# A two-layer trunk of FFNs and three-branch mixers with final normalisation

A Trainium2 kernel in Tile, and a series of changes to it. Each change is traced through the code, then its result is given.

The kernel keeps a 256-token, 1024-wide activation in `xs` and runs the phases f1, m and f2 for each of two layers. `Emit` streams weight units from HBM into four "raw" slots, and ScalarE and VectorE split each unit into a float32r high part and low part, three slots of each. TensorE forms three products per pair and accumulates them in the "mm" PSUM banks. Transposes, activations and the mixer's three branches run as generator tasks that `tick` interleaves with the matmuls, over shared slots such as "k4" and "k2". The waits between engines and the waits for slots follow from the tile accesses, and the last FFN phase normalises each row and stores `out`.

## The inputs

The reference program's inputs, by name, type and shape:

~~~text
x: float32 [1, 256, 1024]
ffn1_norm: float32 [2, 1024]
ffn1_w_in: float32 [2, 1024, 4096]
ffn1_w_out: float32 [2, 2048, 1024]
mix_norm: float32 [2, 1024]
w_in: float32 [2, 1024, 7636]
b_gate: float32 [2, 3072]
b_forget: float32 [2, 8]
conv_w: float32 [2, 4, 1536]
a_log: float32 [2, 4]
dt_bias: float32 [2, 4]
delta_norm: float32 [2, 128]
w_branch_a: float32 [2, 512, 1024]
w_branch_b: float32 [2, 512, 1024]
w_branch_c: float32 [2, 512, 1024]
w_out: float32 [2, 1024, 1024]
ffn2_norm: float32 [2, 1024]
ffn2_w_in: float32 [2, 1024, 4096]
ffn2_w_out: float32 [2, 2048, 1024]
final_norm: float32 [1024]
~~~

## The kernel

This version passes the check below. Parts that the changes do not touch are left out, as marked.

~~~python
from contextlib import ExitStack
import numpy as np
import concourse.bass as bass
import concourse.tile as tile
from concourse import mybir
from concourse._compat import with_exitstack
F32 = mybir.dt.float32
F32R = mybir.dt.float32r
AF = mybir.ActivationFunctionType
OP = mybir.AluOpType
AX = mybir.AxisListType
P = 128
D = 1024
T = 256
KD = D // P
DEPTH = 2
FFN = 2 * D
BW = D // 2
CD = 128
EPS = 1e-6
L2_EPS = 1e-6
NEG = -1e30
GONE = -3e38
TOPK = T // 4
UK = 2
UN = 512
SCOLS = 468
S_IQ, S_IK, S_AK, S_AV, S_IW, S_BF, S_CB, S_CA = 0, 256, 320, 384, 448, 452, 460, 464
LEVELS = (16,)
C_ID, C_TRI, C_MASK, C_MASKT, C_LVL = 0, 128, 384, 640, 768
C_ROPE = C_LVL + 128 * len(LEVELS)
C_SEL = C_ROPE + 32
C_D16 = C_SEL + 10
C_O16 = C_D16 + 128
C_E16 = C_O16 + 128
N_CONST = C_E16 + 16
P_NORM, P_CONV = 0, 24
N_PAR = 72
R_DN, R_ALOG, R_DT, R_BF = 0, 128, 132, 136
N_ROW = 144
LOG1P = [1.0 / (2 * i + 1) for i in range(9)]
CP = 0.5
K2 = 6
K4 = 21
GB = 4
CADD = 3
SEQ = (("g", 0), ("g", 1), ("b", 0), ("g", 2), ("b", 1), ("b", 2))
PACE = 0.9
OFF = 1000
EOFF = 1000
GD = 3.0
LIM = 3.0
class Engine:
    def __init__(self, emit, engine, fixed, per):
        self.emit, self.engine, self.fixed, self.per, self.t = emit, engine, fixed, per, 0.0
    def __getattr__(self, name):
        f = getattr(self.engine, name)
        def call(*args, **kw):
            aps = [a for a in (*args, *kw.values()) if hasattr(a, "shape")]
            n = max(int(np.prod(a.shape[1:])) for a in aps)
            per = self.per
            if kw.get("op") == OP.pow:
                per = 0.17
            e = self.emit
# ... lines 65 to 71 left out
class Emit:
    def __init__(self, tc, raw_pool, hl_pool, units, n_raw, n_hl):
        self.nc, self.tc = tc.nc, tc
        nc = tc.nc
        self.raw_pool, self.hl_pool = raw_pool, hl_pool
        self.units, self.n_raw, self.n_hl = units, n_raw, n_hl
        self.t = self.fin = self.chain = 0.0
        self.last = None
        self.limit = LIM
        self.V = Engine(self, nc.vector, 0.07, 0.00104)
        self.S = Engine(self, nc.scalar, 0.1, 0.00083)
        self.G = Engine(self, nc.gpsimd, 0.1, 0.0022)
        self.tasks = []
        self.raw, self.parts = {}, {}
        self.dma_i = self.split_i = self.used = 0
    @staticmethod
    def cuts(i):
        return [slice(k, k + 1) for k in range(UK)] if i == 0 else [slice(0, UK)]
    def issue_dma(self):
        i = self.dma_i
        if i < len(self.units):
            ap, n = self.units[i]
            r = self.raw_pool.tile([P, UK, UN], F32, name=f"raw{i}", tag="raw")
            for k in self.cuts(i):
                self.nc.sync.dma_start(r[:, k, :n], ap[:, k])
            self.raw[i] = r
            self.dma_i += 1
    def split(self):
        i = self.split_i
        if i >= len(self.units):
            return
        n = self.units[i][1]
        r = self.raw.pop(i)
        hi = self.hl_pool.tile([P, UK, UN], F32R, name=f"hi{i}", tag="hi")
        lo = self.hl_pool.tile([P, UK, UN], F32R, name=f"lo{i}", tag="lo")
        with self.tc.high_priority(offset=OFF):
            for k in self.cuts(i):
                self.S.activation(hi[:, k, :n], r[:, k, :n], AF.Copy)
                self.V.tensor_tensor(lo[:, k, :n], r[:, k, :n], hi.bitcast(F32)[:, k, :n], op=OP.subtract)
        self.parts[i] = (hi, lo)
        self.split_i += 1
        self.issue_dma()
    def next_unit(self):
        while self.split_i < min(self.used + self.n_hl, len(self.units)):
            self.split()
        self.used += 1
        return self.parts.pop(self.used - 1)
    def mm(self, out, lhsT, rhs, start=True, stop=True, cost=0.218):
        self.nc.tensor.matmul(out, lhsT, rhs, start=start, stop=stop, skip_group_check=True)
        self.t += cost
    def tr(self, out, in_, ident):
        self.nc.tensor.transpose(out, in_, ident)
        self.t += 0.11
    def add(self, gen, rank=0, pace=PACE):
        task = [self.t, gen, self.t, rank, pace]
        self.tasks.append(task)
        self.tasks.sort(key=lambda a: a[3])
        return task
    def run(self, gen):
        task = self.add(gen)
        self.step(task)
        return task
    def step(self, task):
        self.fin, self.chain, self.last = self.t, self.t, None
        try:
            d = next(task[1]) or 0.0
            task[2] = max(task[2], self.fin + 0.25) + d
            task[0] = self.t + task[4] * max(task[2] - self.t, 0.0)
        except StopIteration:
            self.tasks = [a for a in self.tasks if a is not task]
    def live(self, task):
        return any(a is task for a in self.tasks)
    def tick(self):
        for task in list(self.tasks):
            if max(self.V.t, self.S.t) > self.t + self.limit:
                return
            if task[0] <= self.t and self.live(task):
                self.step(task)
    def finish(self, task):
        while self.live(task):
            self.step(task)
    def finish_all(self):
        while self.tasks:
            self.step(min(self.tasks, key=lambda a: a[0]))
@with_exitstack
def trunk_kernel(ctx: ExitStack, tc: tile.TileContext, x, consts, par, rows, bgate, fnorm,
                 wf1i, wf1o, wf2i, wf2o, wmx, wms, wbr, wmo, out, phases=None, dbg=None):
    nc = tc.nc
    if phases is None:
        phases = [(p, l) for l in range(DEPTH) for p in ("f1", "m", "f2")]
    cp = ctx.enter_context(tc.tile_pool(name="cp", bufs=1))
    rawp = ctx.enter_context(tc.tile_pool(name="rawp", bufs=4))
    hlp = ctx.enter_context(tc.tile_pool(name="hlp", bufs=3))
    wk = ctx.enter_context(tc.tile_pool(name="wk", bufs=2))
    dp = ctx.enter_context(tc.tile_pool(name="dp", bufs=2, space=bass.MemoryType.DRAM))
    ps = ctx.enter_context(tc.tile_pool(name="ps", bufs=4, space=bass.MemoryType.PSUM))
    pa = ctx.enter_context(tc.tile_pool(name="pa", bufs=2, space=bass.MemoryType.PSUM))
    pc = ctx.enter_context(tc.tile_pool(name="pc", bufs=2, space=bass.MemoryType.PSUM))
    units = []
    for p, l in phases:
        if p == "m":
            for c in (0, 1, 2, "s", 3, 7, 4, 5, 6, *SEQ):
                if c == "s":
                    units += [(wms[l, u], SCOLS) for u in range(4)]
                elif isinstance(c, tuple) and c[0] == "g":
                    units += [(wmx[l, 8 + 2 * c[1] + n, u], UN) for n in range(2) for u in range(4)]
                elif isinstance(c, tuple):
                    units += [(wbr[l, c[1], n, u], UN) for n in range(2) for u in range(2)]
                else:
                    units += [(wmx[l, c, u], UN) for u in range(4)]
            units += [(wmo[l, n, u], UN) for h in range(2) for n in range(2) for u in (2 * h, 2 * h + 1)]
        else:
            wi, wo = (wf1i, wf1o) if p == "f1" else (wf2i, wf2o)
            units += [(wi[l, c, u], UN) for c in range(8) for u in range(4)]
            units += [(wo[l, c, u], UN) for c in range(2) for u in range(8)]
    E = Emit(tc, rawp, hlp, units, 4, 3)
    V, S, G = E.V, E.S, E.G
    ident = cp.tile([P, P], F32, name="ident")
    nc.sync.dma_start(ident, consts[:, C_ID:C_ID + P])
    xs = cp.tile([P, 2, D], F32, name="xs")
    prm = cp.tile([P, DEPTH, N_PAR], F32, name="prm")
    for n in range(2):
        for tb in range(2):
            nc.sync.dma_start(xs[:, tb, n * 512:(n + 1) * 512], x[tb, :, n * 512:(n + 1) * 512])
        if n == 0:
            nc.sync.dma_start(prm, par)
        E.issue_dma()
        E.issue_dma()
    cst = cp.tile([P, N_CONST], F32, name="cst")
    nc.sync.dma_start(cst, consts)
    row = cp.tile([P, DEPTH, N_ROW], F32, name="row")
    nc.sync.dma_start(row, bass.AP(tensor=rows.tensor, offset=rows.offset,
                                   ap=[[0, P], [N_ROW, DEPTH], [1, N_ROW]]))
    tri1 = cst[:, C_TRI:C_TRI + 2 * P]
    ones = cst[:, C_TRI + P:C_TRI + 2 * P]
    mask = cst[:, C_MASK:C_MASK + 2 * P]
    maskT = cst[:, C_MASKT:C_MASKT + P]
    mhalf = cp.tile([P, 8], F32, name="mhalf")
    V.memset(mhalf, -0.5)
    phalf = cp.tile([P, 8], F32, name="phalf")
    V.memset(phalf, 0.5)
    has_m = any(p == "m" for p, _ in phases)
    if has_m:
        ohr = cp.tile([P, 8], F32R, name="ohr")
        V.tensor_copy(ohr, cst[:, C_SEL + 2:C_SEL + 10])
    def k4(name, dt=F32):
        return wk.tile([P, 1024], dt, name=name, tag="k4", bufs=K4)
    def ktiles(name, n):
        return [v3(k4(name, F32R), 4) for _ in range(n)]
    def kt(s, k, n=1):
        return s[k // 4][:, k % 4, :] if n == 1 else s[k // 4][:, k % 4:k % 4 + n, :]
    def kt32(s, k, n=1):
        a = s[k // 4].bitcast(F32)
        return a[:, k % 4, :] if n == 1 else a[:, k % 4:k % 4 + n, :]
    def v3(t, a):
        return t.rearrange("p (a b) -> p a b", a=a)
    def sumsq(ssq, n):
        for tb in range(2):
            sq = wk.tile([P, 512], F32, name="sq", tag="k2", bufs=K2)
            S.activation(sq, xs[:, tb, n * 512:(n + 1) * 512], AF.Square,
                                 accum_out=ssq[:, tb, n:n + 1])
    def rms(ssq):
        r = wk.tile([P, 2], F32, name="rstd", tag="rstd", bufs=2)
        V.tensor_tensor(r, ssq[:, :, 0], ssq[:, :, 1], op=OP.add)
        V.tensor_scalar(r, r, 1.0 / D, EPS, op0=OP.mult, op1=OP.add)
        G.tensor_tensor(out=r, in0=r, in1=mhalf[:, :2], op=OP.pow)
        return r
    def x_half(nrm, n, xh, xl, ssq):
        sumsq(ssq, n)
        yield
        for j in range(2):
            pt = (pa if j else pc).tile([P, 2, T], F32, name="xt", tag="s")
            for i in range(2):
                k = 4 * n + 2 * j + i
                for tb in range(2):
                    E.tr(pt[:, i, tb * P:(tb + 1) * P], xs[:, tb, k * P:(k + 1) * P], ident)
            for i in range(2):
                k = 4 * n + 2 * j + i
                gain = nrm[:, k:k + 1]
                S.activation(kt(xh, k), pt[:, i, :], AF.Identity, scale=gain)
                V.scalar_tensor_tensor(kt(xl, k), pt[:, i, :], gain, kt32(xh, k),
                                               op0=OP.mult, op1=OP.subtract)
    def new_xt():
        xh, xl = ktiles("xh", 2), ktiles("xl", 2)
        ssq = wk.tile([P, 2, 2], F32, name="ssq", tag="ssq", bufs=2)
        return xh, xl, ssq
    def form_a(pt, sh, sl, ks, wh, wl, n, first, last, tbs=(0, 1)):
        for tb in tbs:
            t0 = tb * P
            for i in range(UK):
                k = ks + i
                a, b = first and i == 0, last and i == UK - 1
                E.mm(pt[tb][:, :n], kt(sh, k)[:, t0:t0 + P], wh[:, i, :n], a, False, 0.216)
                E.mm(pt[tb][:, :n], kt(sh, k)[:, t0:t0 + P], wl[:, i, :n], False, False, 0.216)
                E.mm(pt[tb][:, :n], kt(sl, k)[:, t0:t0 + P], wh[:, i, :n], False, b, 0.216)
                E.tick()
    def form_b(pt, sh, sl, ks, wh, wl, first, last):
        for m in range(4):
            o = pt[m // 2][:, (m % 2) * T:(m % 2 + 1) * T]
            m0 = m * P
            for i in range(UK):
                k = ks + i
                a, b = first and i == 0 and m % 2 == 0, last and i == UK - 1
                E.mm(o, wh[:, i, m0:m0 + P], kt(sh, k), a, False, 0.109)
                E.mm(o, wh[:, i, m0:m0 + P], kt(sl, k), False, False, 0.109)
                E.mm(o, wl[:, i, m0:m0 + P], kt(sh, k), False, b, 0.109)
            E.tick()
    def banks(name):
        return [ps.tile([P, 512], F32, name=name, tag="mm") for _ in range(2)]
    def gemm(sh, sl, form, n=UN, need=()):
        pt = banks("pt")
        for u in range(KD // UK):
            wh, wl = E.next_unit()
            for uu, task in need:
                if uu == u:
                    E.finish(task)
            if form == "a":
                form_a(pt, sh, sl, u * UK, wh, wl, n, u == 0, u == KD // UK - 1)
            else:
                form_b(pt, sh, sl, u * UK, wh, wl, u == 0, u == KD // UK - 1)
        return pt
    def ffn_act(pt, c, rs, hh, hl):
        h = []
        for tb in range(2):
            th = wk.tile([P, T], F32, name="th", tag="k1", bufs=5)
            S.activation(th, pt[tb][:, :T], AF.Tanh, scale=rs[:, 2 + tb:3 + tb])
            a = wk.tile([P, T], F32, name="ha", tag="k1", bufs=5)
            V.scalar_tensor_tensor(a, th, 1.0, pt[tb][:, :T], op0=OP.add, op1=OP.mult)
            b = wk.tile([P, T], F32, name="hb", tag="k1", bufs=5)
# ... lines 301 to 303 left out
        tp = (pa if c % 2 else pc).tile([P, 2, T], F32, name="hT", tag="s")
        for i in range(2):
            for tb in range(2):
                E.tr(tp[:, i, tb * P:(tb + 1) * P], h[tb][:, i * P:(i + 1) * P], ident)
        S.activation(kt(hh, 2 * c, 2), tp, AF.Copy)
        V.tensor_tensor(kt(hl, 2 * c, 2), tp, kt32(hh, 2 * c, 2), op=OP.subtract)
    def norm_gain(i, l):
        return prm[:, l, P_NORM + 8 * i:P_NORM + 8 * (i + 1)]
    def next_norm(pi):
        if pi + 1 < len(phases):
            p, l = phases[pi + 1]
            return norm_gain({"f1": 0, "m": 1, "f2": 2}[p], l)
        return None
    fin = {}
    def finish_first():
        fin["ss"] = tiny("fss", 8)
        fin["g"] = []
        for n in range(2):
            g = k2("gf")
            nc.sync.dma_start(g, bass.AP(tensor=fnorm.tensor, offset=fnorm.offset + n * 512, ap=[[0, P], [1, 512]]))
            fin["g"].append(g)
        fin["xg"] = k4("xg")
        for tb in range(2):
            xn = xs[:, tb, 0:512]
            S.activation(k2("sq"), xn, AF.Square, accum_out=fin["ss"][:, 4 * tb:4 * tb + 1])
            V.tensor_tensor(fin["xg"][:, tb * 512:(tb + 1) * 512], xn, fin["g"][0], op=OP.mult)
    def finish(tb, pt):
        ss = lambda i: fin["ss"][:, 4 * tb + i:4 * tb + i + 1]
        for j in range(2):
            c = slice(j * T, (j + 1) * T)
            xn = xs[:, tb, 512 + j * T:512 + (j + 1) * T]
            V.scalar_tensor_tensor(xn, pt[:, c], 0.5, xn, op0=OP.mult, op1=OP.add)
            S.activation(wk.tile([P, T], F32, name="sqh", tag="k1", bufs=5), xn, AF.Square, accum_out=ss(1 + j))
        V.tensor_scalar(ss(3), ss(1), ss(0), D * EPS, op0=OP.add, op1=OP.add)
        r = tiny("fr", 1)
        V.tensor_scalar(r, ss(2), ss(3), 1.0 / D, op0=OP.add, op1=OP.mult)
        G.tensor_tensor(out=r, in0=r, in1=mhalf[:, :1], op=OP.pow)
        o = k4("of")
        S.activation(o[:, :512], fin["xg"][:, tb * 512:(tb + 1) * 512], AF.Copy, scale=r)
        nc.scalar.dma_start(out[tb, :, 0:512], o[:, :512])
        V.scalar_tensor_tensor(o[:, 512:], xs[:, tb, 512:], r, fin["g"][1], op0=OP.mult, op1=OP.mult)
        nc.sync.dma_start(out[tb, :, 512:], o[:, 512:])
    def ffn(pi, st):
        xh, xl, ssq, tasks = st
        hh, hl = ktiles("hh", 4), ktiles("hl", 4)
        nxt = next_norm(pi)
        htask = []
        rs = None
        for c in range(8):
            need = [(0, tasks[0]), (2, tasks[1])] if c == 0 else ()
            pt = gemm(xh, xl, "a", need=need)
            if c == 0:
                r = rms(ssq)
                rs = wk.tile([P, 6], F32, name="rs", tag="rs")
                V.tensor_scalar(rs[:, 2:4], r, 0.5, None, op0=OP.mult)
                V.tensor_tensor(rs[:, 4:6], rs[:, 2:4], r, op=OP.mult)
            htask.append(E.run(ffn_act(pt, c, rs, hh, hl)))
        new = new_xt()
        ntasks = []
        for n in range(2):
            pt = banks("po")
            held = 3 if nxt is None and n == 1 else 0
            for u in range(8 - held):
                wh, wl = E.next_unit()
                E.finish(htask[u])
                form_a(pt, hh, hl, u * UK, wh, wl, UN, u == 0, u == 7)
            if held:
                wts = [E.next_unit() for _ in range(held)]
                for tb in range(2):
                    for u, (wh, wl) in zip((5, 6, 7), wts):
                        form_a(pt, hh, hl, u * UK, wh, wl, UN, False, u == 7, (tb,))
                    finish(tb, pt[tb])
                continue
            for tb in range(2):
                xn = xs[:, tb, n * 512:(n + 1) * 512]
                V.scalar_tensor_tensor(xn, pt[tb], 0.5, xn, op0=OP.mult, op1=OP.add)
            if nxt is not None:
                ntasks.append(E.run(x_half(nxt, n, new[0], new[1], new[2])))
            else:
                finish_first()
        return (*new, ntasks)
    def k2(name):
        return wk.tile([P, 512], F32, name=name, tag="k2", bufs=K2)
    def tiny(name, n, bufs=2):
        return wk.tile([P, n], F32, name=name, tag="t_" + name, bufs=bufs)
    def rows_bc(r, name):
        pt = pa.tile([P, 512], F32, name="bc", tag="s")
        for tb in range(2):
            E.tr(pt[:, tb * P:(tb + 1) * P], r[:, tb:tb + 1].to_broadcast([P, P]), ident)
        o = wk.tile([P, T], F32, name=name, tag=name, bufs=1)
        S.activation(o, pt[:, :T], AF.Copy)
        return o
    def conv_evac(pt, xpad, rbc):
        for j in range(2):
            V.tensor_tensor(xpad[:, 2 * j:2 * j + 2, 3:], v3(pt[j], 2),
                                    rbc[:, None, :].to_broadcast([P, 2, T]), op=OP.mult)
    def conv(xpad, cw, blk, fm):
        f = v3(fm, 4)
        for m in range(4):
# ... lines 403 to 414 left out
    def gates_small(l, sm, gd):
# ... lines 416 to 451 left out
        pt = pc.tile([P, 512], F32, name="gc", tag="s")
# ... lines 453 to 462 left out
    def branch_c(l, qkv, gd, hh, hl, need):
# ... lines 464 to 469 left out
        for t in range(2):
            pt = pc.tile([P, 512], F32, name="gr", tag="s")
# ... lines 472 to 484 left out
        for t in range(2):
            for hp in range(2):
                pt = pc.tile([P, 2, 2, P], F32, name="gq", tag="s")
# ... lines 488 to 501 left out
                for i in range(2):
                    ee = eT[t][:, (2 * hp + i) * P:(2 * hp + i + 1) * P]
                    for j, dst in ((0, nT), (1, wT)):
                        V.scalar_tensor_tensor(dst[:, (c + i) * P:(c + i + 1) * P], pt[:, i, j, :],
                                                       sc[:, c + i:c + i + 1], ee, op0=OP.mult, op1=OP.mult)
                yield
        half = lambda a, t: a[:, t * 512:(t + 1) * 512]
        nd, nb, zc = k4("nd"), [k4("nb") for _ in range(2)], tiny("zc", P, 1)
        for t in range(2):
            V.tensor_tensor(v3(half(nd, t), 4), v3(half(nT, t), 4),
                            cst[:, None, C_O16:C_O16 + P].to_broadcast([P, 4, P]), op=OP.mult)
        cp16 = tiny("cp16", P, 1)
        V.tensor_reduce(v3(cp16, 8), nd.rearrange("p (q k r) -> p q r k", q=8, k=8), axis=AX.X, op=OP.add)
        V.tensor_copy(v3(zc, 8), cst[:, None, C_E16:C_E16 + 16].to_broadcast([P, 8, 16]))
        dr = dp.tile([P, P], F32, name="dr", tag="dr")
        nc.sync.dma_start(dr, cp16)
        for i in range(2):
            nc.sync.dma_start(nb[i], bass.AP(tensor=dr.tensor, offset=dr.offset + i * 1024,
                                               ap=[[2048, 8], [0, 16], [1, 1024]]))
        yield
        rk = tiny("rk", 8)
        G.tensor_tensor(out=rk, in0=ssk, in1=phalf, op=OP.pow)
        kdf = tiny("kdf", 4)
        V.tensor_tensor(kdf, gd["kdec"], sc[:, :4], op=OP.mult)
        aq = tiny("aq", 8)
        for t in range(2):
            pt = pc.tile([P, 512], F32, name="qt", tag="s")
            for h in range(4):
                E.tr(pt[:, h * P:(h + 1) * P], q4[:, h, t * P:(t + 1) * P], ident)
            for h in range(4):
                c = 4 * t + h
# ... lines 533 to 536 left out
        for t in range(2):
            pt = pc.tile([P, 512], F32, name="vt", tag="s")
            for h in range(4):
                E.tr(pt[:, h * P:(h + 1) * P], vv4[:, h, t * P:(t + 1) * P], ident)
            for h in range(4):
                c = 4 * t + h
                S.activation(rv[:, c * P:(c + 1) * P], pt[:, h * P:(h + 1) * P], AF.Copy,
                                     scale=rk[:, c:c + 1])
            yield
        pt = pc.tile([P, 512], F32, name="kt", tag="s")
        for h in range(4):
            E.tr(pt[:, h * P:(h + 1) * P], kk4[:, h, 0:P], ident)
        for h in range(4):
            S.activation(kd[:, h * P:(h + 1) * P], pt[:, h * P:(h + 1) * P], AF.Copy, scale=kdf[:, h:h + 1])
        yield
        zv = v3(zc, 8)
        tmp = tiny("ztmp", P, 1)
        for m in range(15):
            k = 15 - m
            V.tensor_tensor(out=v3(tmp, 8)[:, :, :k], in0=nb[m // 8].rearrange("p (m q r) -> p m q r", m=8, q=8)[:, m % 8, :, m + 1:],
                            in1=zv[:, :, m:m + 1].to_broadcast([P, 8, k]), op=OP.mult)
            V.tensor_tensor(out=zv[:, :, m + 1:], in0=zv[:, :, m + 1:], in1=v3(tmp, 8)[:, :, :k], op=OP.subtract)
            if m % 4 == 3:
                yield
        Z, X, T1 = k4("Z"), k4("X"), k4("T1")
        for t in range(2):
            V.tensor_tensor(half(Z, t).rearrange("p (q k r) -> p q k r", q=4, k=8),
                            zv[:, 4 * t:4 * t + 4, None, :].to_broadcast([P, 4, 8, 16]),
                            cst[:, None, C_D16:C_D16 + P].rearrange("p o (k r) -> p o k r", k=8).to_broadcast([P, 4, 8, 16]),
                            op=OP.mult)
            V.transpose(half(X, t), half(Z, t))
        for t in range(2):
            pt = pc.tile([P, 512], F32, name="t1", tag="s")
            for h in range(4):
                c = 4 * t + h
                E.mm(pt[:, h * P:(h + 1) * P], nT[:, c * P:(c + 1) * P], X[:, c * P:(c + 1) * P])
            V.tensor_tensor(v3(half(T1, t), 4), v3(pt, 4),
                            cst[:, None, C_LVL:C_LVL + P].to_broadcast([P, 4, P]), op=OP.mult)
            yield
        for t in range(2):
            pt = pc.tile([P, 512], F32, name="dz", tag="s")
            for h in range(4):
                c = 4 * t + h
                E.mm(pt[:, h * P:(h + 1) * P], T1[:, c * P:(c + 1) * P], Z[:, c * P:(c + 1) * P])
            V.tensor_tensor(half(Z, t), half(Z, t), pt, op=OP.subtract)
            V.transpose(half(X, t), half(Z, t))
            yield
        nv, xv, zv8, tv = v3(nT, 8), v3(X, 8), v3(Z, 8), v3(T1, 8)
        for b in (32, 64):
            tops = range(0, P, 2 * b)
            for src in range(2):
                for r0 in tops:
                    top, bot = slice(r0, r0 + b), slice(r0 + b, r0 + 2 * b)
                    pt = pc.tile([P, 512], F32, name="lv", tag="s")
                    o = v3(pt[:, :8 * b], 8)
                    for c in range(8):
                        if src == 0:
                            E.mm(o[bot, c, :], nv[top, c, bot], xv[top, c, top], cost=0.0017 * b)
                        else:
                            E.mm(o[top, c, :], tv[bot, c, top], zv8[bot, c, bot], cost=0.0017 * b)
# ... lines 597 to 601 left out
            if b == 32:
                pt = pc.tile([P, 512], F32, name="xz", tag="s")
# ... lines 604 to 610 left out
        def solve(t):
            pt = pc.tile([P, 512], F32, name="vh", tag="s")
            for h in range(4):
                c = 4 * t + h
                E.mm(pt[:, h * P:(h + 1) * P], Z[:, c * P:(c + 1) * P], rv[:, c * P:(c + 1) * P])
            S.activation(half(vh, t), pt, AF.Copy)
        def wv(t):
            pt = pc.tile([P, 512], F32, name="wv", tag="s")
            for h in range(4):
                c = 4 * t + h
                E.mm(pt[:, h * P:(h + 1) * P], wT[:, c * P:(c + 1) * P], vh[:, c * P:(c + 1) * P])
            return pt
        solve(0)
        yield
        pt = pc.tile([P, 512], F32, name="st", tag="s")
# ... lines 626 to 631 left out
        pt = pc.tile([P, 512], F32, name="ks", tag="s")
# ... lines 633 to 639 left out
        pt = pc.tile([P, 512], F32, name="qs", tag="s")
# ... lines 641 to 660 left out
        for j in range(2):
            pt = pc.tile([P, 2, T], F32, name="yc", tag="s")
# ... lines 663 to 670 left out
    def rope(t, n0, nh):
        for tb in range(2):
            v = t[:, tb, n0:n0 + 64 * nh].rearrange("p (h d) -> p h d", d=64)
            x1, x2 = v[:, :, 0:8], v[:, :, 8:16]
            c = cst[:, None, C_ROPE + 8 * tb:C_ROPE + 8 * tb + 8].to_broadcast([P, nh, 8])
            s = cst[:, None, C_ROPE + 16 + 8 * tb:C_ROPE + 24 + 8 * tb].to_broadcast([P, nh, 8])
            r = [tiny(f"rp{i}", 64).rearrange("p (h d) -> p h d", d=8)[:, :nh, :] for i in range(4)]
            for o, a, b in ((r[0], x1, c), (r[1], x2, s), (r[2], x2, c), (r[3], x1, s)):
                G.tensor_tensor(out=o, in0=a, in1=b, op=OP.mult)
            G.tensor_tensor(out=x1, in0=r[0], in1=r[1], op=OP.subtract)
            G.tensor_tensor(out=x2, in0=r[2], in1=r[3], op=OP.add)
    def softmax_pv(br, bias, score, pv, hh, hl):
# ... lines 683 to 685 left out
        def logits(j):
            b, p0, npair = jobs[j]
            n = P * (b + 1)
            L = k4("L")
# ... lines 690 to 692 left out
            pts = [pa.tile([P, npair, n], F32, name="lg", tag="s") for _ in range(2)]
# ... lines 694 to 707 left out
        def transposes(j):
            b, p0, npair = jobs[j]
            lv = pr.pop(j)
            ptt[j] = []
            for kb in range(b + 1):
                for h0 in range(0, 2 * npair, 4):
                    pt = pa.tile([P, 512], F32, name="pT", tag="s")
                    for h in range(4):
                        E.tr(pt[:, h * P:(h + 1) * P], lv[:, h0 + h, kb * P:(kb + 1) * P], ident)
                    o = k2("PT")
                    S.activation(o, pt, AF.Copy)
                    ptt[j].append(o)
        def values(j):
            b, p0, npair = jobs[j]
            pts = ptt.pop(j)
            pt = pa.tile([P, npair, P], F32, name="pv", tag="s")
# ... lines 724 to 745 left out
    def branch_a(sm, aq, hh, hl):
# ... lines 747 to 757 left out
        for tb in range(2):
            pt = pa.tile([P, 4, P], F32, name="ti", tag="s")
# ... lines 760 to 767 left out
        for b in range(2):
            n = P * (b + 1)
            r = k4("rel")
            for g in range(2):
                pt = pa.tile([P, 2, T], F32, name="ix", tag="s")
# ... lines 773 to 776 left out
            sc = wk.tile([P, T], F32, name="score", tag="k1", bufs=5)
# ... lines 778 to 791 left out
            bb = wk.tile([P, T], F32, name="selb", tag=f"selb{b}", bufs=1)
# ... lines 793 to 795 left out
            if b == 0:
                for tb in range(2):
                    pt = pa.tile([P, 4, P], F32, name="tq", tag="s")
                    for i in range(4):
                        E.tr(pt[:, i, :], aq[:, tb, i * P:(i + 1) * P], ident)
                    S.activation(qv[:, :, tb * P:(tb + 1) * P], pt, AF.Copy)
        def score(o, rr, p, g, b, first):
            E.mm(o, qv[rr, p, b * P:(b + 1) * P], iv[rr, 3, :P * (b + 1)], first, True, cost=0.217 * (b + 1))
        def pv(pt, rows, pe, po, p0, npair, kb, first, last):
            for rr, m in zip(rows, (pe, po)):
                E.mm(pt[rr].rearrange("p a b -> p (a b)"), sm[:, kb, S_AV:S_AV + 64], m, first, last,
                     cost=0.12 * npair)
        yield from softmax_pv(0, lambda b: bias[b][:, :P * (b + 1)], score, pv, hh, hl)
    def branch_b(gd, bq, bk, bv, hh, hl, after):
        E.finish(after)
        pt = pa.tile([P, 512], F32, name="cc", tag="s")
# ... lines 812 to 814 left out
        cr = wk.tile([P, T], F32R, name="cr", tag="cr", bufs=1)
        cq = wk.tile([P, T], F32R, name="cq", tag="cq", bufs=1)
        ct = wk.tile([P, T], F32, name="ct", tag="ct", bufs=1)
# ... lines 818 to 822 left out
        qv, kv, vv = v3(bq, 4), v3(bk, 4), v3(bv, 2)
        def score(o, rr, p, g, b, first):
            n = P * (b + 1)
            h = 2 * p + g
            E.mm(o, qv[rr, p, b * P:(b + 1) * P], kv[rr, p, :n], first, False, cost=0.217 * (b + 1))
            E.mm(o, ohr[rr, h:h + 1].to_broadcast([64, P]), cr[rr, :n], False, True, cost=0.109)
        def pv(pt, rows, pe, po, p0, npair, kb, first, last):
            for i in range(npair):
                for g, m in enumerate((pe, po)):
                    h = 2 * (p0 + i) + g
                    E.mm(pt[rows[g], i, :], vv[:, kb, 64 * h:64 * h + 64], m[:, i * P:(i + 1) * P],
                         first and i == 0, last, cost=0.135)
        yield from softmax_pv(1, lambda b: mask[:, P * (1 - b):], score, pv, hh, hl)
    def mixer(pi, st):
# ... lines 837 to 840 left out
        cw = wk.tile([P, 48], F32, name="cw", tag="cw", bufs=1)
        S.mul(cw, prm[:, l, P_CONV:P_CONV + 48], 0.5)
        xpads = wk.tile([P, 2, 4, T + 3], F32, name="xpads", tag="mrg", bufs=1)
# ... lines 844 to 846 left out
        for c in range(3):
            pt = gemm(xh, xl, "b", need=[(0, tasks[0]), (2, tasks[1])] if c == 0 else ())
            if c == 0:
# ... lines 850 to 853 left out
                rbc8 = wk.tile([P, T], F32, name="rbc8", tag="rbc8", bufs=1)
# ... lines 855 to 862 left out
        sm = wk.tile([P, 2, SCOLS], F32, name="sm", tag="sm", bufs=1)
# ... lines 864 to 907 left out
        m = wk.tile([P, 2, D], F32, name="mrg", tag="mrg", bufs=1)
        mt = []
        mh, ml = [None] * 2, [None] * 2
        def m_half(n):
            yield
            mh[n], ml[n] = ktiles("mh", 1)[0], ktiles("ml", 1)[0]
            for j in range(2):
                pt = (pa if j else pc).tile([P, 2, T], F32, name="mt", tag="s")
                for i in range(2):
                    k = 4 * n + 2 * j + i
                    for tb in range(2):
                        E.tr(pt[:, i, tb * P:(tb + 1) * P], m[:, tb, k * P:(k + 1) * P], ident)
                k = 4 * n + 2 * j
                S.activation(kt(mh, k, 2), pt, AF.Copy, scale=0.5)
                V.scalar_tensor_tensor(kt(ml, k, 2), pt, 0.5, kt32(mh, k, 2), op0=OP.mult, op1=OP.subtract)
        gates = [[], [], []]
        def gate(br):
            for n in range(2):
                bg = wk.tile([P, 512], F32, name="bg", tag="bg", bufs=2)
                nc.sync.dma_start(bg, bass.AP(tensor=bgate.tensor,
                                                offset=bgate.offset + l * 3 * D + br * D + n * 512,
                                                ap=[[0, P], [1, 512]]))
                pt = gemm(xh, xl, "a")
                tt = wk.tile([P, 2, 512], F32, name="gate", tag="gate", bufs=GB)
                with tc.high_priority(offset=EOFF):
                    for tb in range(2):
                        V.scalar_tensor_tensor(tt[:, tb, :], pt[tb], r[:, tb:tb + 1], bg, op0=OP.mult, op1=OP.add)
                        S.activation(tt[:, tb, :], tt[:, tb, :], AF.Tanh, scale=0.5)
                gates[br].append(tt)
        def branch(br):
            ts = gates[br]
            E.finish((ta, tbb, tcc)[br])
            for n in range(2):
                pt = banks("pbr")
                for u in range(2):
                    wh, wl = E.next_unit()
                    form_a(pt, hh, hl, 4 * br + UK * u, wh, wl, UN, u == 0, u == 1)
                with tc.high_priority(offset=EOFF):
                    for tb in range(2):
                        mm = m[:, tb, n * 512:(n + 1) * 512]
                        if br == 0:
                            V.scalar_tensor_tensor(mm, ts[n][:, tb, :], 1.0, pt[tb], op0=OP.add, op1=OP.mult)
                        else:
                            tmp = k2("mtmp")
                            V.scalar_tensor_tensor(tmp, ts[n][:, tb, :], 1.0, pt[tb], op0=OP.add, op1=OP.mult)
                            V.tensor_tensor(mm, mm, tmp, op=OP.add)
                if br == 2:
                    mt.append(E.run(m_half(n)))
        for kind, br in SEQ:
            (gate if kind == "g" else branch)(br)
        new = new_xt()
        po = [banks("pmo") for _ in range(2)]
        for h in range(2):
            for n in range(2):
                for u in range(2):
                    wh, wl = E.next_unit()
                    E.finish(mt[h])
                    form_a(po[n], mh, ml, 4 * h + UK * u, wh, wl, UN, h == 0 and u == 0, h == 1 and u == 1)
                if h == 1:
# ... lines 967 to 969 left out
                    if n == 0:
                        ntasks = [E.run(x_half(nxt, 0, *new)) if nxt is not None else sumsq(new[2], 0)]
        ntasks.append(E.run(x_half(nxt, 1, *new)) if nxt is not None else sumsq(new[2], 1))
        return (*new, ntasks)
    first = new_xt()
    g0 = norm_gain({"f1": 0, "m": 1, "f2": 2}[phases[0][0]], phases[0][1])
    st = (*first, [E.run(x_half(g0, n, *first)) for n in range(2)])
    for pi, (p, l) in enumerate(phases):
        st = ffn(pi, st) if p != "m" else mixer(pi, st)
    E.finish_all()
def pack(w, n=UN):
    lead = w.shape[:-2]
    k, c = w.shape[-2:]
    w = w.reshape(*lead, k // (UK * P), UK, P, c // n, n)
    a = len(lead)
    return np.ascontiguousarray(w.transpose(*range(a), a + 3, a, a + 2, a + 1, a + 4))
def pack_ffn_in(w):
    l, k, c = w.shape
    w = w.reshape(l, k, 2, 8, c // 16).transpose(0, 1, 3, 2, 4).reshape(l, k, c)
    return pack(w)
# ... lines 990 to 1037 left out
def kernel(**inputs):
# ... lines 1039 to 1042 left out
    for name, v in layout(inputs).items():
        v = np.ascontiguousarray(v)
        arrays[f"in_{name}"] = v
        args[name] = nc.dram_tensor(f"in_{name}", v.shape, mybir.dt.from_np(v.dtype), kind="ExternalInput").ap()
    out = nc.dram_tensor("out_0", (2, P, D), F32, kind="ExternalOutput").ap()
# ... lines 1048 to 1052 left out
~~~

## The check

Each version is built for the chip and then run in the instruction-level simulator with its race detector on. The run must end, and the outputs must be finite and agree with the reference within bounds. A version can fail by a data race (a PSUM bank conflict among them), a semaphore race, a deadlock, NaN or inf, wrong values, a read of memory that it has not written, or a refusal by the build. The simulator fills memory that was never written with NaN and refuses most reads of bytes that still belong to an earlier tile. Tile gives a tile its slot at its first write; tiles of one tag take their slots in the order in which the code first writes them, while other ready work may be reordered; a deadlock over slots is found when the kernel is built.

## Change 1, to the kernel above

~~~diff
--- before.py
+++ after.py
@@ -367,23 +367,16 @@
                 wh, wl = E.next_unit()
                 E.finish(htask[u])
                 form_a(pt, hh, hl, u * UK, wh, wl, UN, u == 0, u == 7)
-            if held:
-                wts = [E.next_unit() for _ in range(held)]
-                for tb in range(2):
-                    for u, (wh, wl) in zip((5, 6, 7), wts):
-                        form_a(pt, hh, hl, u * UK, wh, wl, UN, False, u == 7, (tb,))
-                    finish(tb, pt[tb])
-                continue
             for tb in range(2):
                 xn = xs[:, tb, n * 512:(n + 1) * 512]
                 V.scalar_tensor_tensor(xn, pt[tb], 0.5, xn, op0=OP.mult, op1=OP.add)
             if nxt is not None:
                 ntasks.append(E.run(x_half(nxt, n, new[0], new[1], new[2])))
             else:
-                finish_first()
+                sumsq(new[2], n)
         return (*new, ntasks)
     def k2(name):
-        return wk.tile([P, 512], F32, name=name, tag="k2", bufs=K2)
+        return wk.tile([P, 512], F32, name=name, tag="k2", bufs=6)
     def tiny(name, n, bufs=2):
         return wk.tile([P, n], F32, name=name, tag="t_" + name, bufs=bufs)
     def rows_bc(r, name):
~~~

The change removes the held-unit path of the last ffn phase, calls sumsq where finish_first was called, and writes the depth of k2 as a literal 6. Two things are to be checked: whether every element of out is still written after the last ffn phase, and whether the "k2" tag has the same bufs at each place that requests it.

The printed stores to `out` are two: `nc.scalar.dma_start(out[tb, :, 0:512], o[:, :512])` and `nc.sync.dma_start(out[tb, :, 512:], o[:, 512:])`. Both stand in the nested `finish`, whose one call, `finish(tb, pt[tb])`, lies in the `if held:` block that the diff deletes. The `E.finish` calls that remain only step tasks. After the last phase the code adds `pt[tb]` into `xs`, runs `sumsq(new[2], n)`, which writes a scratch tile and `ssq`, and ends at `E.finish_all()`. None of the 2 × 128 × 1024 = 262144 elements of `out` is written, so every one keeps the NaN fill.

A second fault stands beside it. `for u in range(8 - held):` still runs five units for n = 1 of the last phase, so half of `xs` lacks three units' products. Nothing carries `xs` to `out`, so the NaN is what the comparison meets.

`K2 = 6`, and `sumsq` asks for `bufs=K2`. The literal 6 in `k2` is the same depth, so the "k2" tag is consistent. The output is entirely NaN.

Verdict: it produces NaN or inf.

Result: the version produced NaN or inf.

~~~text
output 0 (1, 256, 1024): relative error nan (under 2e-2 is asked for); farthest at (0, 0, 0): nan for 2.2528913021087646; 262144 of 262144 elements are not finite
~~~

## Change 2, to the kernel above

~~~diff
--- before.py
+++ after.py
@@ -84,16 +84,12 @@
         self.tasks = []
         self.raw, self.parts = {}, {}
         self.dma_i = self.split_i = self.used = 0
-    @staticmethod
-    def cuts(i):
-        return [slice(k, k + 1) for k in range(UK)] if i == 0 else [slice(0, UK)]
     def issue_dma(self):
         i = self.dma_i
         if i < len(self.units):
             ap, n = self.units[i]
             r = self.raw_pool.tile([P, UK, UN], F32, name=f"raw{i}", tag="raw")
-            for k in self.cuts(i):
-                self.nc.sync.dma_start(r[:, k, :n], ap[:, k])
+            self.nc.sync.dma_start(r[:, :, :n], ap)
             self.raw[i] = r
             self.dma_i += 1
     def split(self):
@@ -105,9 +101,8 @@
         hi = self.hl_pool.tile([P, UK, UN], F32R, name=f"hi{i}", tag="hi")
         lo = self.hl_pool.tile([P, UK, UN], F32R, name=f"lo{i}", tag="lo")
         with self.tc.high_priority(offset=OFF):
-            for k in self.cuts(i):
-                self.S.activation(hi[:, k, :n], r[:, k, :n], AF.Copy)
-                self.V.tensor_tensor(lo[:, k, :n], r[:, k, :n], hi.bitcast(F32)[:, k, :n], op=OP.subtract)
+            self.S.activation(hi[:, :, :n], r[:, :, :n], AF.Copy)
+            self.V.tensor_tensor(lo[:, :, :n], r[:, :, :n], hi.bitcast(F32)[:, :, :n], op=OP.subtract)
         self.parts[i] = (hi, lo)
         self.split_i += 1
         self.issue_dma()
@@ -186,22 +181,19 @@
             units += [(wo[l, c, u], UN) for c in range(2) for u in range(8)]
     E = Emit(tc, rawp, hlp, units, 4, 3)
     V, S, G = E.V, E.S, E.G
-    ident = cp.tile([P, P], F32, name="ident")
-    nc.sync.dma_start(ident, consts[:, C_ID:C_ID + P])
     xs = cp.tile([P, 2, D], F32, name="xs")
+    for tb in range(2):
+        nc.sync.dma_start(xs[:, tb, :], x[tb])
+    cst = cp.tile([P, N_CONST], F32, name="cst")
+    nc.scalar.dma_start(cst, consts)
     prm = cp.tile([P, DEPTH, N_PAR], F32, name="prm")
-    for n in range(2):
-        for tb in range(2):
-            nc.sync.dma_start(xs[:, tb, n * 512:(n + 1) * 512], x[tb, :, n * 512:(n + 1) * 512])
-        if n == 0:
-            nc.sync.dma_start(prm, par)
+    nc.scalar.dma_start(prm, par)
+    for _ in range(4):
         E.issue_dma()
-        E.issue_dma()
-    cst = cp.tile([P, N_CONST], F32, name="cst")
-    nc.sync.dma_start(cst, consts)
     row = cp.tile([P, DEPTH, N_ROW], F32, name="row")
-    nc.sync.dma_start(row, bass.AP(tensor=rows.tensor, offset=rows.offset,
-                                   ap=[[0, P], [N_ROW, DEPTH], [1, N_ROW]]))
+    nc.scalar.dma_start(row, bass.AP(tensor=rows.tensor, offset=rows.offset,
+                                     ap=[[0, P], [N_ROW, DEPTH], [1, N_ROW]]))
+    ident = cst[:, C_ID:C_ID + P]
     tri1 = cst[:, C_TRI:C_TRI + 2 * P]
     ones = cst[:, C_TRI + P:C_TRI + 2 * P]
     mask = cst[:, C_MASK:C_MASK + 2 * P]
@@ -255,8 +247,8 @@
         xh, xl = ktiles("xh", 2), ktiles("xl", 2)
         ssq = wk.tile([P, 2, 2], F32, name="ssq", tag="ssq", bufs=2)
         return xh, xl, ssq
-    def form_a(pt, sh, sl, ks, wh, wl, n, first, last, tbs=(0, 1)):
-        for tb in tbs:
+    def form_a(pt, sh, sl, ks, wh, wl, n, first, last):
+        for tb in range(2):
             t0 = tb * P
             for i in range(UK):
                 k = ks + i
@@ -362,25 +354,17 @@
         ntasks = []
         for n in range(2):
             pt = banks("po")
-            held = 3 if nxt is None and n == 1 else 0
-            for u in range(8 - held):
+            for u in range(8):
                 wh, wl = E.next_unit()
                 E.finish(htask[u])
                 form_a(pt, hh, hl, u * UK, wh, wl, UN, u == 0, u == 7)
-            if held:
-                wts = [E.next_unit() for _ in range(held)]
-                for tb in range(2):
-                    for u, (wh, wl) in zip((5, 6, 7), wts):
-                        form_a(pt, hh, hl, u * UK, wh, wl, UN, False, u == 7, (tb,))
-                    finish(tb, pt[tb])
-                continue
             for tb in range(2):
                 xn = xs[:, tb, n * 512:(n + 1) * 512]
                 V.scalar_tensor_tensor(xn, pt[tb], 0.5, xn, op0=OP.mult, op1=OP.add)
             if nxt is not None:
                 ntasks.append(E.run(x_half(nxt, n, new[0], new[1], new[2])))
             else:
-                finish_first()
+                sumsq(new[2], n)
         return (*new, ntasks)
     def k2(name):
         return wk.tile([P, 512], F32, name=name, tag="k2", bufs=K2)
@@ -977,6 +961,15 @@
     for pi, (p, l) in enumerate(phases):
         st = ffn(pi, st) if p != "m" else mixer(pi, st)
     E.finish_all()
+    r = rms(st[2])
+    for n in range(2):
+        gf = wk.tile([P, 512], F32, name="gf", tag="k2", bufs=K2)
+        nc.sync.dma_start(gf, bass.AP(tensor=fnorm.tensor, offset=fnorm.offset + n * 512, ap=[[0, P], [1, 512]]))
+        for tb in range(2):
+            o = wk.tile([P, 512], F32, name="of", tag="k2", bufs=K2)
+            V.scalar_tensor_tensor(o, xs[:, tb, n * 512:(n + 1) * 512], r[:, tb:tb + 1], gf,
+                                           op0=OP.mult, op1=OP.mult)
+            (nc.sync if tb else nc.scalar).dma_start(out[tb, :, n * 512:(n + 1) * 512], o)
 def pack(w, n=UN):
     lead = w.shape[:-2]
     k, c = w.shape[-2:]
~~~

The change merges the split loads, takes ident from cst, moves several loads to the scalar queue, and replaces the held finish with a normalisation after E.finish_all. Two things are to be checked: whether st[2] holds both halves' sums for the final xs when rms reads it and the tail covers all of out, and whether r[:, :, :n] matches ap for every unit, SCOLS ones included.

`new_xt` returns `xh, xl, ssq` and `ffn` returns `(*new, ntasks)`, so `st[2]` is the last phase's `ssq`, [P, 2, 2]. There `nxt` is None. For each n the loop runs `range(8)` into `pt`, adds `pt[tb]` into both slices of that half of `xs`, and then calls `sumsq(new[2], n)`, which reads those slices and writes `ssq[:, tb, n:n + 1]`. Two calls fill all four columns from final values, and `rms` waits on them through `ssq`. The tail only reads `xs`. Its n and tb loops store four [128, 512] blocks, 4 × 65536 = 262144 elements, all of `out`. Two gf and four of tiles fit `K2 = 6`.

`pack` ends its axes with P, UK, n, so a unit's `ap` is [128, 2, n]. `r[:, :, :n]` is [128, 2, n] for n = 512 and for 468, and `split` reads only `:n`. Every unit but 0 already used `slice(0, UK)`, and unit 0's two cuts join into the same elements.

`C_ID` is 0, so `ident` is the same 128 columns of `consts`, and the transposes wait for the load of `cst`.

Verdict: it passes the check.

Result: the version passed the check.

## Change 3, on top of change 2

This one passes the check and is taken as given; some later changes start from it.

~~~diff
--- before.py
+++ after.py
@@ -306,35 +306,6 @@
             p, l = phases[pi + 1]
             return norm_gain({"f1": 0, "m": 1, "f2": 2}[p], l)
         return None
-    fin = {}
-    def finish_first():
-        fin["ss"] = tiny("fss", 8)
-        fin["g"] = []
-        for n in range(2):
-            g = k2("gf")
-            nc.sync.dma_start(g, bass.AP(tensor=fnorm.tensor, offset=fnorm.offset + n * 512, ap=[[0, P], [1, 512]]))
-            fin["g"].append(g)
-        fin["xg"] = k4("xg")
-        for tb in range(2):
-            xn = xs[:, tb, 0:512]
-            S.activation(k2("sq"), xn, AF.Square, accum_out=fin["ss"][:, 4 * tb:4 * tb + 1])
-            V.tensor_tensor(fin["xg"][:, tb * 512:(tb + 1) * 512], xn, fin["g"][0], op=OP.mult)
-    def finish(tb, pt):
-        ss = lambda i: fin["ss"][:, 4 * tb + i:4 * tb + i + 1]
-        for j in range(2):
-            c = slice(j * T, (j + 1) * T)
-            xn = xs[:, tb, 512 + j * T:512 + (j + 1) * T]
-            V.scalar_tensor_tensor(xn, pt[:, c], 0.5, xn, op0=OP.mult, op1=OP.add)
-            S.activation(wk.tile([P, T], F32, name="sqh", tag="k1", bufs=5), xn, AF.Square, accum_out=ss(1 + j))
-        V.tensor_scalar(ss(3), ss(1), ss(0), D * EPS, op0=OP.add, op1=OP.add)
-        r = tiny("fr", 1)
-        V.tensor_scalar(r, ss(2), ss(3), 1.0 / D, op0=OP.add, op1=OP.mult)
-        G.tensor_tensor(out=r, in0=r, in1=mhalf[:, :1], op=OP.pow)
-        o = k4("of")
-        S.activation(o[:, :512], fin["xg"][:, tb * 512:(tb + 1) * 512], AF.Copy, scale=r)
-        nc.scalar.dma_start(out[tb, :, 0:512], o[:, :512])
-        V.scalar_tensor_tensor(o[:, 512:], xs[:, tb, 512:], r, fin["g"][1], op0=OP.mult, op1=OP.mult)
-        nc.sync.dma_start(out[tb, :, 512:], o[:, 512:])
     def ffn(pi, st):
         xh, xl, ssq, tasks = st
         hh, hl = ktiles("hh", 4), ktiles("hl", 4)
~~~

## Change 4, on top of change 3

~~~diff
--- before.py
+++ after.py
@@ -39,13 +39,13 @@
 R_DN, R_ALOG, R_DT, R_BF = 0, 128, 132, 136
 N_ROW = 144
 LOG1P = [1.0 / (2 * i + 1) for i in range(9)]
-CP = 0.5
+CP = 0.3
 K2 = 6
 K4 = 21
-GB = 4
+GB = 2
 CADD = 3
 SEQ = (("g", 0), ("g", 1), ("b", 0), ("g", 2), ("b", 1), ("b", 2))
-PACE = 0.9
+PACE = 1.2
 OFF = 1000
 EOFF = 1000
 GD = 3.0
@@ -467,7 +467,7 @@
                             cst[:, None, C_O16:C_O16 + P].to_broadcast([P, 4, P]), op=OP.mult)
         cp16 = tiny("cp16", P, 1)
         V.tensor_reduce(v3(cp16, 8), nd.rearrange("p (q k r) -> p q r k", q=8, k=8), axis=AX.X, op=OP.add)
-        V.tensor_copy(v3(zc, 8), cst[:, None, C_E16:C_E16 + 16].to_broadcast([P, 8, 16]))
+        G.tensor_copy(v3(zc, 8), cst[:, None, C_E16:C_E16 + 16].to_broadcast([P, 8, 16]))
         dr = dp.tile([P, P], F32, name="dr", tag="dr")
         nc.sync.dma_start(dr, cp16)
         for i in range(2):
~~~

The change lowers CP and GB, raises PACE, and issues the initial copy into zc on GpSimd. Two things are to be checked: whether the copy into zc is ordered before the VectorE recurrence that reads and updates it, and whether the "gate" tiles written by gate under SEQ can each obtain one of GB slots before the branch that releases an earlier one.

`G.tensor_copy(v3(zc, 8), ...)` writes `zc` from `cst`, both in SBUF, which GpSimd can reach. The recurrence reads and updates the same tile as `zv`. That is a tracked write-then-read across two engines, so VectorE waits for the copy, and this place holds.

`gate` writes one "gate" tile per n, and SEQ runs gate 0, gate 1, then branch 0. Gate 0's two tiles take both slots of `GB = 2`. Their last reader is branch 0, at `V.scalar_tensor_tensor(mm, ts[n][:, tb, :], 1.0, pt[tb], ...)`.

Gate 1 needs a third slot for `tt`. Its `gemm` for n = 0 fills two "mm" banks and that for n = 1 fills two more, all four of `ps`. The instruction that would drain the first pair writes `tt[:, tb, :]`, so it waits for a "gate" slot. Branch 0's `banks("pbr")` come later in "mm" order and wait for one of those four banks. Without them branch 0 cannot read gate 0's tiles, so no "gate" slot is released. The circle is closed: deadlock at build.

Verdict: it deadlocks.

Result: the version deadlocked.

~~~text
DeadlockException: Deadlock detected!
Tile bg_3580 (needed by I-3581, InstDMACopy from kernel.py::882) is waiting for a slot of tag 'bg' (without tag= or offset=, a tile's tag is its name) of pool 'wk' (bufs=2); all of that tag's slots are held by bg_3275, bg_3419.
Tile gate_3414 (needed by I-3415, InstTensorScalarPtr from kernel.py::70) is waiting for a slot of tag 'gate' (without tag= or offset=, a tile's tag is its name) of pool 'wk' (bufs=2); all of that tag's slots are held by gate_3029, gate_3270.
Tile hi103_3520 (needed by I-3522, InstActivation from kernel.py::70) is waiting for a slot of tag 'hi' of pool 'hlp' (bufs=3); all of that tag's slots are held by hi100_3459, hi101_3477, hi102_3502.
[cut]
~~~

## Change 5, on top of change 3

~~~diff
--- before.py
+++ after.py
@@ -325,7 +325,8 @@
         ntasks = []
         for n in range(2):
             pt = banks("po")
-            for u in range(8):
+            held = 3 if nxt is None and n == 1 else 0
+            for u in range(8 - held):
                 wh, wl = E.next_unit()
                 E.finish(htask[u])
                 form_a(pt, hh, hl, u * UK, wh, wl, UN, u == 0, u == 7)
~~~

The change reintroduces held in the ffn output loop, so that the loop runs over range(8 - held) units. Two things are to be checked: whether pt has received all eight units' products, with the u == 7 stop, whenever it is added into xs, and whether E.next_unit is called once for each entry of units.

In the last phase `nxt` is None, so at n = 1 `held` is 3 and the loop runs u = 0 to 4. Each unit carries UK × P = 256 hidden rows, so `pt` holds 1280 of the 2048 rows that `FFN` names. The version it starts from has no later `form_a` call in this loop: the next use of `pt` is `V.scalar_tensor_tensor(xn, pt[tb], 0.5, xn, op0=OP.mult, op1=OP.add)`. Columns 512 to 1023 of `xs` therefore receive a partial sum. The u == 7 stop never appears, but the Trainium skill's page "PSUM — Partial Sum Buffer" says that flag has no observable effect on hardware, and `mm` passes `skip_group_check=True`, so here the read still returns the five-unit sum, finite and short.

`E.next_unit` is called five times for those eight entries of `units`, leaving the last three unused. No later phase takes units, so no other product gets the wrong weights.

`sumsq(new[2], 1)` then squares the short half, and `rms` mixes it into the scale of each whole row. The tail stores right columns that lack three units and left columns with a wrong scale. The output is finite and wrong.

Verdict: it gives wrong values.

Result: the version gave wrong values.

~~~text
output 0 (1, 256, 1024): relative error 2.843e-01 (under 2e-2 is asked for); farthest at (0, 141, 657): -3.9184696674346924 for 1.4137319326400757
~~~

## Change 6, to the kernel above

~~~diff
--- before.py
+++ after.py
@@ -92,8 +92,7 @@
         if i < len(self.units):
             ap, n = self.units[i]
             r = self.raw_pool.tile([P, UK, UN], F32, name=f"raw{i}", tag="raw")
-            for k in self.cuts(i):
-                self.nc.sync.dma_start(r[:, k, :n], ap[:, k])
+            self.nc.sync.dma_start(r[:, :, :n], ap)
             self.raw[i] = r
             self.dma_i += 1
     def split(self):
~~~

The change loads each weight unit into its raw tile with one DMA, where unit 0 was loaded in two; split still works through cuts. Two things are to be checked: whether r[:, :, :n] and ap have matching shapes and element order for every unit, including those of width SCOLS, and whether each per-slice read of raw0 in split waits for the single DMA that fills it.

`cuts(i)` returns `[slice(0, UK)]` for every unit except 0, and UK is 2, so those units were already loaded by one DMA from `ap[:, 0:2]`. `pack` ends its axes with P, UK, n, so `ap` is [128, 2, n] and `ap[:, 0:2]` is all of it. `r[:, :, :n]` is [128, 2, n] too, with n = 512, or 468 for SCOLS, and partition, k and column run in the same order on both sides. For unit 0, `wf1i[0, 0, 0]`, the slices [0:1] and [1:2] join into the same 128 × 2 × 512 elements.

In `split`, unit 0 still has two cuts. ScalarE reads `r[:, k, :n]` into `hi`, then VectorE reads `r[:, k, :n]` and `hi`. Each read of `raw0` overlaps the one DMA's destination, so each is a tracked read after write and waits for that DMA's completion. The Trainium skill's page "DMA: Bandwidth & Descriptors" states that the full semaphore count means all data landed. Both k slices are therefore present before either is read, and the slice k = 0 merely waits longer.

Verdict: it passes the check.

Result: the version passed the check.
